# A change to a kernel

A Trainium2 kernel in Tile. Each change is traced through the code before it is run; then its result is given, and at the end why.

## The inputs

From the reference program:

~~~python
D_MODEL = 2048
BATCH = 1
SEQ = 256
DEPTH = 1
CHUNK = 64
HEAD_DIM = 128
D_MIX = D_MODEL
W_A = 6 * HEAD_DIM
W_B = 6 * HEAD_DIM
N_POOL_GROUPS = 4
POOL_WINDOWS = (2, 4, 8, 16)
G_C = HEAD_DIM
W_C = N_POOL_GROUPS * G_C
D_IN_TOT = 3 * W_A + 2 * W_B + W_C
K_SHORT = 3
K_CONFORMER = 31
K_FFN = 3
D_FF = 5632
RMS_EPS = 1e-6
LN_EPS = 1e-5
kernel_name = "hybrid_conv_pool_streaming_trunk"
_drawn_inputs = setup_inputs
def setup_inputs(seed: int = 0) -> dict:
    key = jax.random.key(seed)
    ks = jax.random.split(key, 20)
    f32 = jnp.float32
    nrm = lambda k, shape, scale: jax.random.normal(k, shape, f32) * scale
    gain = lambda k, shape: 1.0 + 0.05 * jax.random.normal(k, shape, f32)
    return {
        "x": jax.random.normal(ks[0], (BATCH, SEQ, D_MODEL), f32),
        "norm_mix_pre": gain(ks[1], (DEPTH, D_MODEL)),
        "norm_mix_post": gain(ks[2], (DEPTH, D_MODEL)),
        "norm_ffn_pre": gain(ks[3], (DEPTH, D_MODEL)),
        "norm_ffn_post": gain(ks[4], (DEPTH, D_MODEL)),
        "w_in": nrm(ks[5], (DEPTH, D_MODEL, D_IN_TOT), D_MODEL ** -0.5),
        "conv_a_w": nrm(ks[6], (DEPTH, K_SHORT, W_A), K_SHORT ** -0.5),
        "conv_b_w": nrm(ks[7], (DEPTH, K_CONFORMER, W_B), K_CONFORMER ** -0.5),
        "conv_b_bias": nrm(ks[8], (DEPTH, W_B), 0.01),
        "ln_b_gain": gain(ks[9], (DEPTH, W_B)),
        "ln_b_bias": nrm(ks[10], (DEPTH, W_B), 0.01),
        "pool_w": nrm(ks[11], (DEPTH, N_POOL_GROUPS, G_C, G_C), G_C ** -0.5),
        "pool_scale": 1.0 + 0.1 * jax.random.normal(ks[12], (DEPTH, W_C), f32),
        "w_out": nrm(ks[13], (DEPTH, D_MIX, D_MODEL), D_MIX ** -0.5),
        "w_up": nrm(ks[14], (DEPTH, D_MODEL, 2 * D_FF), D_MODEL ** -0.5),
        "conv_ffn_w": nrm(ks[15], (DEPTH, K_FFN, 2 * D_FF), K_FFN ** -0.5),
        "conv_ffn_bias": nrm(ks[16], (DEPTH, 2 * D_FF), 0.01),
        "w_down": nrm(ks[17], (DEPTH, D_FF, D_MODEL), D_FF ** -0.5),
    }
def setup_inputs(seed=0):
    import zlib
    import numpy as np
    out = dict(_drawn_inputs(seed))
    spreads = {}
    factors = {'conv_b_bias': 6.861, 'ln_b_gain': 2.693, 'ln_b_bias': 22.232, 'conv_ffn_bias': 6.916}
    for name, (base, spread) in spreads.items():
        noise = np.random.default_rng([zlib.crc32(name.encode()), seed]).standard_normal(out[name].shape)
        drawn = base * np.exp(spread * noise) if base else spread * noise
        out[name] = __import__('jax').numpy.asarray(drawn.astype(out[name].dtype))
    for name, factor in factors.items():
        out[name] = (out[name] * factor).astype(out[name].dtype)
    return out
~~~

## The kernel

This version passes the check below.

~~~python
from contextlib import ExitStack
import concourse.bass as bass
import concourse.tile as tile
from concourse import mybir
from concourse.masks import make_identity
from concourse._compat import with_exitstack
F32 = mybir.dt.float32
F32R = mybir.dt.float32r
BF16 = mybir.dt.bfloat16
AF = mybir.ActivationFunctionType
ALU = mybir.AluOpType
P = 128
T = 256
D = 2048
KD = D // P
N_HEADS = 6
N_POOL = 4
K_B = 31
KF = 44
RMS_EPS = 1e-6
LN_EPS = 1e-5
WINDOWS = (2, 4, 8, 16)
_FIELDS = [
    ("g_mix", KD), ("g_post", KD), ("g_ffn", KD), ("ca", 3 * N_HEADS), ("cb", K_B * N_HEADS),
    ("cbb", N_HEADS), ("lng", N_HEADS), ("lnb", N_HEADS), ("ps", N_POOL), ("cf", 3 * 2 * KF),
    ("cfb", 2 * KF),
]
_AT, _n = {}, 0
for _name, _w in _FIELDS:
    _AT[_name] = _n
    _n += _w
NV = _n
GROUP_IN, GROUP_UP = 4, 8
IN_PAIRS = (
    [("head", i, (18 + i, 24 + i)) for i in range(N_HEADS)]
    + [("pool", g, (30 + g, 31 + g)) for g in range(0, N_POOL, 2)]
    + [
        x
        for i in range(0, N_HEADS, 2)
        for x in (
            ("cv", i, (6 + i, 12 + i)),
            ("cv", i + 1, (7 + i, 13 + i)),
            ("b", i, (i, i + 1)),
        )
    ]
)
IN_ORDER = [m for _, _, pair in IN_PAIRS for m in pair]
OUT_ORDER = [12, 13, 14, 15] + list(range(0, 12))
FREE = 10
OUT_TILES = (
    [(k, m) for k in range(FREE) for m in range(8)]
    + [(k, m) for k in range(FREE) for m in range(8, 12)]
    + [(k, m) for g in (0, 4, 8) for k in range(FREE, KD) for m in range(g, g + 4)]
    + [(k, m) for m in range(12, KD) for k in range(KD)]
)
UP_ORDER = [x for j in range(KF) for x in (j, KF + j)]
NATURAL = list(range(KF))
PAD = 8
AHEAD = 4
SLOT, SPLIT, TAP = 11.2, 4.9, 1.65
LOAD = {"head": 2.8, "pool": 3.2, "cv": 3.2, "b": 2.8}
@with_exitstack
def trunk_kernel(ctx: ExitStack, tc, xt, xr, vec, g_row, pool_w, w_in, w_out, w_up, w_down, out):
    nc = tc.nc
    const = ctx.enter_context(tc.tile_pool(name="const", bufs=1))
    units = ctx.enter_context(tc.tile_pool(name="units", bufs=5))
    psum = ctx.enter_context(tc.tile_pool(name="psum", bufs=3, space=bass.MemoryType.PSUM))
    psmall = ctx.enter_context(tc.tile_pool(name="psmall", bufs=2, space=bass.MemoryType.PSUM))
    stat = ctx.enter_context(tc.tile_pool(name="stat", bufs=2))
    stream = (
        [w_in[i] for i in range(68)]
        + [w_out[i] for i in range(32)]
        + [w_up[i] for i in range(176)]
        + [w_down[i] for i in range(88)]
    )
    raws, parts = {}, {}
    pinned, loading = [True], [True]
    def pin(ins, where=pinned):
        if where[0]:
            tc.keep_in_program_order(ins)
        return ins
    class InOrder:
        def __init__(self, engine):
            self.engine = engine
        def __getattr__(self, name):
            issue = getattr(self.engine, name)
            return lambda *a, **kw: pin(issue(*a, **kw))
    tensor, vector, scalar, gpsimd = (
        InOrder(e) for e in (nc.tensor, nc.vector, nc.scalar, nc.gpsimd)
    )
    def cut(pieces):
        n = 1024 // pieces
        return [slice(c * n, (c + 1) * n) for c in range(pieces)]
    def load(i, pieces=1):
        raws[i] = units.tile([P, 1024], F32, tag="raw", bufs=4, name=f"raw{i}")
        for s in cut(pieces):
            pin(nc.sync.dma_start(raws[i][:, s], stream[i][:, s]), loading)
    def split_hi(i, pieces=1, ahead=None):
        if i not in raws:
            load(i)
        hi = units.tile([P, 1024 + PAD], F32R, tag="whi", name=f"whi{i}")[:, :1024]
        lo = units.tile([P, 1024 + PAD], F32R, tag="wlo", name=f"wlo{i}")[:, :1024]
        parts[i] = (hi, lo)
        for j, s in enumerate(cut(pieces)):
            if ahead:
                ahead(j)
            pin(nc.scalar.activation(hi[:, s], raws[i][:, s], AF.Copy))
    def split_lo(i, pieces=1, ahead=None):
        raw = raws.pop(i)
        hi, lo = parts[i]
        for j, s in enumerate(cut(pieces)):
            if ahead:
                ahead(j)
            pin(nc.vector.tensor_tensor(
                lo[:, s], raw[:, s], hi[:, s].bitcast(F32), ALU.subtract
            ))
    done = [0]
    def ahead(i, fn=None):
        todo = range(done[0], min(i + AHEAD + 1, len(stream)))
        done[0] = max(done[0], todo.stop)
        for j in todo:
            split_hi(j)
            if fn:
                fn()
                fn = None
            split_lo(j)
        if fn:
            fn()
    background, late, waiting = [], [], []
    clock, closed, credit = [0], [False], [0.0]
    def work(cost, fn):
        background.append((cost, fn))
    def later(n, fn, cost=0):
        late.append((clock[0] + n, fn, cost))
    def begin(u):
        clock[0] += 1
        credit[0] = min(credit[0], TAP) + SLOT - SPLIT
        due = [e for e in late if e[0] <= clock[0]]
        for e in due:
            late.remove(e)
            credit[0] -= e[2]
            e[1]()
        ahead(u)
        while waiting:
            evacuate = waiting.pop(0)
            credit[0] -= evacuate[0]
            evacuate[1]()
        while background and not closed[0] and credit[0] >= background[0][0]:
            cost, fn = background.pop(0)
            credit[0] -= cost
            fn()
    def finish_background():
        while background or late:
            while background and not closed[0]:
                background.pop(0)[1]()
            if late:
                late.pop(0)[1]()
    xT = const.tile([P, KD, T], F32, name="xT")
    vec_sb = const.tile([P, NV], F32, name="vec_sb")
    n_first = 3 * KD
    def load_x(k, n):
        src = xt[k // 4][:, (k % 4) * T : (k % 4 + n) * T]
        pin(nc.sync.dma_start(xT[:, k : k + n].rearrange("p k t -> p (k t)"), src), loading)
    load_x(0, 2)
    scalar.dma_start(vec_sb[:, :n_first], vec[:, :n_first])
    load(0, 2)
    for c in range(1, 4):
        load_x(2 * c, 2)
        load(c)
    idle = const.tile([P, P], BF16, name="idle")
    vector.memset(idle, 0.0)
    table = const.tile([P, 1], F32, name="table")
    scalar.activation(table, idle[:, :1], AF.Copy)
    def banks(name):
        return psum.tile([P, 2, 512], F32, tag="mm", name=name)
    def keep_busy(n):
        warm = banks("warm")[:, 0]
        for _ in range(n):
            tc.keep_in_program_order(
                tensor.matmul(
                    warm, idle, idle[:, None, :].to_broadcast([P, 4, P]), start=True, stop=True
                )
            )
    keep_busy(10)
    def v(name, i):
        return vec_sb[:, _AT[name] + i : _AT[name] + i + 1]
    ones = const.tile([P, P], F32, name="ones")
    gpsimd.memset(ones, 1.0)
    ident = const.tile([P, P], F32, name="ident")
    make_identity(nc, ident)
    mhalf = const.tile([P, 2], F32, name="mhalf")
    gpsimd.memset(mhalf, -0.5)
    def rsqrt(ssq, n, count, eps, name):
        m = stat.tile([P, n], F32, tag=f"m{n}", name=f"m_{name}")
        pin(nc.vector.tensor_scalar(m, ssq, 1.0 / count, eps, ALU.mult, ALU.add))
        r = stat.tile([P, n], F32, tag=f"r{n}", name=f"r_{name}")
        gpsimd.tensor_tensor(r, m, mhalf[:, :n], ALU.pow)
        return r
    def squares_by_token(parts_, name):
        ps = psmall.tile([P, 512], F32, tag="small", name=f"ss_{name}")
        cols = [(t, o) for t in parts_ for o in range(0, t.shape[-1], T)]
        for h in range(2):
            for n, (t, o) in enumerate(cols):
                tensor.matmul(
                    ps[:, h : h + 1], t[:, o + h * P : o + (h + 1) * P], ones[:, :1],
                    start=(n == 0), stop=(n == len(cols) - 1),
                )
        return ps[:, :2]
    def token_rsqrt(parts_, count, eps, name):
        return rsqrt(squares_by_token(parts_, name), 2, count, eps, name)
    def over_partitions(r, name):
        ps = psmall.tile([P, 512], F32, tag="small", name=f"bc_{name}")
        for h in range(2):
            tensor.matmul(
                ps[:, h * P : (h + 1) * P], r[:, h : h + 1].to_broadcast([P, P]), ident,
                start=True, stop=True,
            )
        return ps[:, :T]
    def product(ps, w_hi, w_lo, h, opens, last, part=None):
        terms = [(0, w_hi, h[:, 0]), (1, w_hi, h[:, 1]), (2, w_lo, h[:, 0])]
        if part is not None:
            terms = terms[part : part + 1]
        for n, w, x in terms:
            tensor.matmul(
                ps, w, x, start=opens and n == 0, stop=last and n == 2, skip_group_check=True
            )
    def wide_product(ps, w_hi, w_lo, h, opens, last):
        def by_lo():
            tensor.matmul(ps[:, :T], w_lo, h[:, 0], start=False, stop=False)
        if last:
            by_lo()
        tensor.matmul(ps, w_hi, h, start=opens, stop=last)
        if not last:
            by_lo()
    def mm_column(u0, ps, ht, order=NATURAL, wide=False):
        for h in range(2):
            begin(u0 + h)
            whi, wlo = parts.pop(u0 + h)
            for kk in range(8):
                k = 8 * h + kk
                c = slice(kk * P, (kk + 1) * P)
                args = (whi[:, c], wlo[:, c], ht[:, order[k]], k == 0, k == KD - 1)
                if wide:
                    wide_product(ps, *args)
                else:
                    product(ps[:, :T], *args)
    def mm_pair(u0, name, ht, order=NATURAL, wide=False):
        ps = banks(name)
        mm_column(u0, ps[:, 0], ht, order, wide)
        mm_column(u0 + 2, ps[:, 1], ht, order, wide)
        return ps if wide else ps[:, :, :T]
    def mm_group(u0, name, ht, n, before, order=NATURAL):
        pss = []
        for m in range(n // 4):
            ps = banks(f"{name}{m}")
            pss += [ps[:, j].rearrange("p (j t) -> p j t", j=2) for j in range(2)]
        rows = 8 // n
        for u in range(KD // rows):
            for kk in range(rows):
                before(rows * u + kk)
            begin(u0 + u)
            whi, wlo = parts.pop(u0 + u)
            for kk in range(rows):
                k = rows * u + kk
                for part in range(3):
                    for m in range(n):
                        c = slice((kk * n + m) * P, (kk * n + m + 1) * P)
                        product(
                            pss[m // 2][:, m % 2], whi[:, c], wlo[:, c], ht[:, order[k]],
                            k == 0 and m % 2 == 0, k == KD - 1, part,
                        )
        return pss
    def padded(pool, name, **kw):
        t = pool.tile([P, KD, 2 * T + PAD], F32R, name=name, **kw)
        return t[:, :, : 2 * T].rearrange("p k (j t) -> p k j t", j=2)
    def twice(t):
        return t[:, None, :].to_broadcast([P, 2, T])
    with tc.tile_pool(name="mix", bufs=1) as mix, tc.tile_pool(name="mixt", bufs=2) as mixt:
        h1 = padded(const, "h1", tag="ht")
        stats = {}
        yo = mix.tile([P, KD, T], F32, name="yo")
        x_rows = yo.rearrange("p k t -> p (k t)")
        sq_x = stat.tile([P, 2, 2], F32, tag="sq_x", bufs=1, name="sq_x")
        def load_rows(j):
            c = slice(j * 1024, (j + 1) * 1024)
            pin(nc.sync.dma_start(x_rows[:, c], xr[:, c]), loading)
        def square_rows(j):
            c = slice(j * 1024, (j + 1) * 1024)
            scalar.activation(
                x_rows[:, c], x_rows[:, c], AF.Square,
                accum_out=sq_x[:, j // 2, j % 2 : j % 2 + 1],
            )
        def make_hi(k, ht, gain):
            pin(nc.scalar.activation(ht[:, k, 0], xT[:, k], AF.Copy, scale=v(gain, k)))
        def make_lo(k, ht, gain):
            pin(nc.vector.scalar_tensor_tensor(
                ht[:, k, 1], xT[:, k], v(gain, k), ht[:, k, 0].bitcast(F32),
                ALU.mult, ALU.subtract,
            ))
        def step(n):
            ks = (2 * n, 2 * n + 1)
            if n > 3:
                load_x(2 * n, 2)
            if n:
                for k in ks:
                    make_hi(k, h1, "g_mix")
                split_hi(n, 2 if n < 3 else 1)
                for k in ks:
                    make_lo(k, h1, "g_mix")
                split_lo(n, 2 if n < 3 else 1)
            else:
                split_hi(0, 2, ahead=lambda j: make_hi(j, h1, "g_mix"))
                split_lo(0, 2, ahead=lambda j: make_lo(j, h1, "g_mix"))
            if n > 3:
                load_rows(n - 4)
            for j in {5: (0,), 6: (1,), 7: (2, 3)}.get(n, ()):
                square_rows(j)
            done[0] = n + 1
        def scales_a():
            total = stat.tile([P, 2], F32, tag="m2", name="ss_x")
            vector.tensor_reduce(total, sq_x, mybir.AxisListType.X, ALU.add)
            stats["rx"] = rsqrt(total, 2, D, RMS_EPS, "x")
        def start(k):
            if k % 2 == 0:
                for n in range(done[0], min(k // 2 + AHEAD + 1, KD // 2)):
                    step(n)
            if k == 8:
                later(2, scales_a)
                later(6, lambda: token_scales())
            if k == 12:
                pin(nc.sync.dma_start(vec_sb[:, n_first:], vec[:, n_first:]), loading)
        first = mm_group(0, "in", h1, GROUP_IN, start)
        edge = mix.tile([P, N_POOL, 16], F32, name="edge")
        for g, w in enumerate(WINDOWS):
            for t in range(w - 1):
                gpsimd.memset(edge[:, g, t : t + 1], float(w) / (t + 1))
        pw_sb = mix.tile([P, N_POOL, P], F32, name="pw_sb")
        pin(nc.sync.dma_start(pw_sb, pool_w.rearrange("g c d -> c g d")), loading)
        loading[0] = False
        y_t = padded(mix, "y_t")
        glu6 = mix.tile([P, N_HEADS, T], F32, name="glu6")
        acc6 = mix.tile([P, N_HEADS, 2, T], F32, name="acc6")
        totals = [mix.tile([P, T], F32, name=f"lnt{j}") for j in range(2)]
        def token_scales():
            bc = over_partitions(stats["rx"], "x")
            r_bc = mix.tile([P, T], F32, name="r_bc")
            scalar.activation(r_bc, bc, AF.Copy)
            rr_bc = mix.tile([P, T], F32, name="rr_bc")
            scalar.activation(rr_bc, bc, AF.Square)
            stats["r"], stats["rr"] = r_bc, rr_bc
        def keep_hi(k, y):
            scalar.activation(y_t[:, k, 0], y, AF.Copy)
        def keep_lo(k, y):
            vector.tensor_tensor(y_t[:, k, 1], y, y_t[:, k, 0].bitcast(F32), ALU.subtract)
        def keep(k, y):
            keep_hi(k, y)
            keep_lo(k, y)
        def tmp(name):
            return mixt.tile([P, T], F32, tag="t", bufs=7, name=name)
        heads = {}
        def head_glu(i, ps):
            vg = mixt.tile([P, 2, T], F32, tag="vg", name=f"vg{i}")
            vector.tensor_tensor(vg, ps, twice(stats["r"]), ALU.mult)
            scalar.activation(vg[:, 1], vg[:, 1], AF.Sigmoid)
            glu = glu6[:, i]
            gpsimd.tensor_tensor(glu, vg[:, 0], vg[:, 1], ALU.mult)
            acc = [acc6[:, i, j] for j in range(2)]
            cb = lambda s: v("cb", (K_B - 1 - s) * N_HEADS + i)
            def open_():
                scalar.activation(
                    acc[0], glu, AF.Identity, scale=cb(0), bias=v("cbb", i)
                )
                scalar.activation(acc[1], glu, AF.Copy, scale=cb(1))
            def tap(s):
                a, o = acc[s % 2], s - s % 2
                vector.scalar_tensor_tensor(
                    a[:, o:], glu[:, : T - o], cb(s), a[:, o:], ALU.mult, ALU.add
                )
            def close():
                gpsimd.tensor_tensor(
                    acc[0][:, 1:], acc[0][:, 1:], acc[1][:, : T - 1], ALU.add
                )
                if i:
                    a = heads[0][0] if i == 1 else totals[0]
                    gpsimd.tensor_tensor(totals[0], a, acc[0], ALU.add)
            heads[i] = acc
            def enqueue():
                work(0, open_)
                for s in range(2, K_B):
                    work(TAP, lambda s=s: tap(s))
                work(0, close)
            later(1, enqueue)
        def layer_norm():
            acc = [heads[i][0] for i in range(N_HEADS)]
            sq = [heads[i][1] for i in range(N_HEADS)]
            tot = totals
            def mean():
                closed[0] = True
                later(5, mean_product)
            def mean_product():
                ps = psmall.tile([P, 512], F32, tag="small", name="ln_mean")
                tensor.matmul(ps[:, :T], ones, tot[0], start=True, stop=True)
                mu = mix.tile([P, T], F32, name="mu")
                scalar.activation(mu, ps[:, :T], AF.Copy, scale=1.0 / (N_HEADS * P))
                stats["mu"] = mu
                closed[0] = False
            def centre(i):
                vector.tensor_tensor(acc[i], acc[i], stats["mu"], ALU.subtract)
                scalar.activation(sq[i], acc[i], AF.Square)
                if i:
                    a = sq[0] if i == 1 else tot[1]
                    gpsimd.tensor_tensor(tot[1], a, sq[i], ALU.add)
            def variance():
                closed[0] = True
                later(3, variance_product)
            def variance_product():
                stats["rl"] = token_rsqrt([tot[1]], N_HEADS * P, LN_EPS, "ln")
                later(1, spread)
            def spread():
                stats["ln"] = over_partitions(stats["rl"], "ln")
                closed[0] = False
            def finish(i):
                if i < N_HEADS:
                    vector.tensor_tensor(acc[i], acc[i], stats["ln"], ALU.mult)
                    scalar.activation(
                        acc[i], acc[i], AF.Silu, scale=v("lng", i), bias=v("lnb", i)
                    )
                    keep_hi(N_HEADS + i, acc[i])
                if i:
                    keep_lo(N_HEADS + i - 1, acc[i - 1])
            work(0, mean)
            for i in range(N_HEADS):
                work(TAP, lambda i=i: centre(i))
            work(0, variance)
            for i in range(N_HEADS + 1):
                work(2 * TAP, lambda i=i: finish(i))
        def pool_group(g, u):
            w = WINDOWS[g]
            pad = 16
            up = mixt.tile([P, pad + T], F32, tag="up", name=f"up{g}")
            gpsimd.memset(up[:, :pad], 0.0)
            vector.tensor_tensor(up[:, pad:], u, stats["r"], ALU.mult)
            s, step, at = up, 1, 0
            while step < w:
                n = mixt.tile([P, pad + T], F32, tag="t", bufs=7, name=f"win{g}_{step}")
                at += step
                gpsimd.tensor_tensor(
                    n[:, at:], s[:, at:], s[:, at - step : pad + T - step], ALU.add
                )
                s, step = n, 2 * step
            def close():
                vector.tensor_tensor(
                    s[:, pad : pad + w - 1], s[:, pad : pad + w - 1], edge[:, g, : w - 1],
                    ALU.mult,
                )
                pooled = tmp(f"pooled{g}")
                vector.scalar_tensor_tensor(
                    pooled, s[:, pad:], 1.0 / w, up[:, pad:], ALU.mult, ALU.subtract
                )
                later(4, lambda: product(pooled), 2)
            def product(pooled):
                ps = psmall.tile([P, 512], F32, tag="small", name=f"pool{g}")
                tensor.matmul(ps[:, :T], pw_sb[:, g], pooled, start=True, stop=True)
                k = 2 * N_HEADS + g
                scalar.activation(y_t[:, k, 0], ps[:, :T], AF.Copy, scale=v("ps", g))
                vector.scalar_tensor_tensor(
                    y_t[:, k, 1], ps[:, :T], v("ps", g), y_t[:, k, 0].bitcast(F32),
                    ALU.mult, ALU.subtract,
                )
            later(3, close, 3)
        def short_conv(i, ps):
            ca = lambda k: v("ca", k * N_HEADS + i)
            cv = tmp(f"cv{i}")
            vector.tensor_tensor(cv, ps[:, 0], stats["rr"], ALU.mult)
            vector.tensor_tensor(cv, ps[:, 1], cv, ALU.mult)
            a = tmp(f"sa{i}")
            scalar.activation(a, cv, AF.Copy, scale=ca(2))
            stats[f"a{i}"] = a
            def taps():
                for s in (1, 2):
                    vector.scalar_tensor_tensor(
                        a[:, s:], cv[:, : T - s], ca(2 - s), a[:, s:], ALU.mult, ALU.add
                    )
            later(1, taps, 2 * TAP)
        def short_gate(i, ps):
            br = mixt.tile([P, 2, T], F32, tag="vg", name=f"br{i}")
            vector.tensor_tensor(br, ps, twice(stats["r"]), ALU.mult)
            for j in range(2):
                gpsimd.tensor_tensor(br[:, j], br[:, j], stats.pop(f"a{i + j}"), ALU.mult)
            later(2, lambda: [keep(i + j, br[:, j]) for j in range(2)], 2 * TAP)
        def evacuate(kind, i, ps):
            if kind == "head":
                head_glu(i, ps)
                if i == N_HEADS - 1:
                    later(1, layer_norm)
            elif kind == "pool":
                for j in range(2):
                    pool_group(i + j, ps[:, j])
            elif kind == "cv":
                short_conv(i, ps)
            else:
                short_gate(i, ps)
        def wait_for(kind, i, ps):
            waiting.append((LOAD[kind], lambda: evacuate(kind, i, ps)))
        u0 = 8
        for (kind, i, _), ps in zip(IN_PAIRS, first):
            later(2, lambda kind=kind, i=i, ps=ps: wait_for(kind, i, ps))
        for kind, i, _ in IN_PAIRS[GROUP_IN // 2 :]:
            ps = mm_pair(u0, f"in_{kind}{i}", h1)
            u0 += 4
            wait_for(kind, i, ps)
        sum_y = mix.tile([P, 2, T], F32, tag="sum", name="sum_y")
        last_sq = mix.tile([P, T], F32, name="last_sq")
        gx, gy = [mix.tile([P, T], F32, name=f"first_{n}") for n in "xy"]
        def gains_of_first():
            scalar.activation(gx, xT[:, 0], AF.Copy, scale=v("g_ffn", 0))
            scalar.activation(gy, yo[:, 0], AF.Copy, scale=v("g_ffn", 0))
        def out_tiles(m, ps, n=2):
            sq = sum_y
            if m:
                sq = mixt.tile([P, 2, T], F32, tag="sq", name=f"sqy{m}")
            scalar.activation(sq[:, :n], ps[:, :n], AF.Square)
            if m:
                gpsimd.tensor_tensor(sum_y[:, :n], sum_y[:, :n], sq[:, :n], ALU.add)
            for j in range(n):
                scalar.activation(
                    yo[:, m + j], ps[:, j], AF.Copy, scale=v("g_post", m + j)
                )
        def most_squares():
            m = stat.tile([P, 2], F32, tag="m2y", name="m_y15")
            vector.tensor_scalar(
                m, squares_by_token([sum_y.rearrange("p j t -> p (j t)")], "y15"),
                1.0 / D, RMS_EPS, ALU.mult, ALU.add,
            )
            stats["m_y"] = m
        halves = {}
        def out_bank(m):
            if m in halves:
                return
            n = {0: 4, 4: 4, 8: 4, 12: 2, 14: 1, 15: 1}[m]
            ps = banks(f"o{m}").rearrange("p b (j t) -> p (b j) t", j=2)
            for j in range(n):
                halves[m + j] = ps[:, j : j + 1]
                if j % 2 == 0 and n > 1:
                    halves[m + j, m + j + 1] = ps[:, j : j + 2]
        for n in range(0, len(OUT_TILES), 8):
            if OUT_TILES[n][0] == FREE:
                finish_background()
            begin(u0)
            whi, wlo = parts.pop(u0)
            for j, (k, m) in enumerate(OUT_TILES[n : n + 8]):
                if k == 0 and m not in halves:
                    out_bank(m)
                c = slice(j * P, (j + 1) * P)
                product(
                    halves[m][:, 0], whi[:, c], wlo[:, c], y_t[:, OUT_ORDER[k]],
                    k == 0 and (m % 2 == 0 or m == KD - 1), k == KD - 1,
                )
                if k == KD - 1 and m % 2 and m < KD - 2:
                    later(1, lambda m=m: out_tiles(m - 1, halves[m - 1, m]))
                elif k == KD - 1 and m == KD - 2:
                    later(1, lambda m=m: out_tiles(m, halves[m], 1))
                    later(1, gains_of_first)
                    later(2, most_squares)
            u0 += 1
        last = halves[KD - 1][:, 0]
        pin(nc.scalar.activation(last_sq, last, AF.Square))
        m_y = stat.tile([P, 2], F32, tag="m2", name="m_y")
        ps = squares_by_token([last_sq], "y")
        pin(nc.vector.scalar_tensor_tensor(
            m_y, ps, 1.0 / D, stats["m_y"], ALU.mult, ALU.add
        ))
        r = stat.tile([P, 2], F32, tag="r2", name="r_y")
        gpsimd.tensor_tensor(r, m_y, mhalf, ALU.pow)
        keep_busy(5)
        r_y = over_partitions(r, "y")
        keep_busy(4)
        ahead(u0)
        pin(nc.scalar.activation(yo[:, KD - 1], last, AF.Copy, scale=v("g_post", KD - 1)))
        h2 = padded(const, "h2", tag="ht")
        sum_2 = const.tile([P, T], F32, name="sum_2")
        def scale_y(kg, ks=None):
            ks = ks or slice(2 * kg, 2 * kg + 2)
            r = r_y[:, None, :].to_broadcast([P, ks.stop - ks.start, T])
            pin(nc.vector.tensor_tensor(yo[:, ks], yo[:, ks], r, ALU.mult))
        def add_x(kg, ks=None):
            ks = ks or slice(2 * kg, 2 * kg + 2)
            vector.tensor_tensor(xT[:, ks], xT[:, ks], yo[:, ks], ALU.add)
            for k in range(ks.start, ks.stop):
                if k:
                    make_hi(k, h2, "g_ffn")
        def first_row():
            vector.tensor_tensor(gy, gy, r_y, ALU.mult)
            vector.tensor_tensor(h2[:, 0, 0], gx, gy, ALU.add)
            vector.tensor_tensor(gx, gx, gy, ALU.add)
            vector.tensor_tensor(h2[:, 0, 1], gx, h2[:, 0, 0].bitcast(F32), ALU.subtract)
        def parts_of(kg):
            for k in (2 * kg, 2 * kg + 1):
                make_lo(k, h2, "g_ffn")
        def weave(k):
            ahead(u0 + k, lambda: elementwise(k))
        def elementwise(k):
            kg, odd = divmod(k, 2)
            if k == 0:
                first_row()
                for j in (1, 0):
                    scale_y(0, slice(j, j + 1))
                    add_x(0, slice(j, j + 1))
                make_lo(1, h2, "g_ffn")
            if not odd:
                if kg < 7:
                    scale_y(kg + 1)
                    add_x(kg + 1)
            else:
                if kg < 7:
                    parts_of(kg + 1)
                sq = mixt.tile([P, 2, T], F32, tag="sq", name=f"sq2{kg}")
                pin(nc.scalar.activation(sq, xT[:, 2 * kg : 2 * kg + 2], AF.Square))
                for j in range(2):
                    a = (sq[:, 0], sum_2)[kg > 0]
                    if kg or j:
                        gpsimd.tensor_tensor(sum_2, a, sq[:, j], ALU.add)
        first = mm_group(u0, "up", h2, GROUP_UP, weave)
        u0 += 16
    with tc.tile_pool(name="ffn", bufs=1) as ffn, tc.tile_pool(name="ffnt", bufs=2) as ffnt:
        g_hi = ffn.tile([P, KF, T], F32R, name="g_hi")
        g_lo = ffn.tile([P, KF, T], F32R, name="g_lo")
        r2_bc = ffn.tile([P, T], F32, name="r2_bc")
        def scales():
            r_2 = token_rsqrt([sum_2], D, RMS_EPS, "x2")
            later(1, lambda: spread(r_2))
            for i, n in enumerate((1, 2, 4, 6)):
                later(n, lambda i=i: gate(i, first[i]))
        def spread(r_2):
            bc = over_partitions(r_2, "x2")
            pinned[0] = False
            nc.scalar.activation(r2_bc, bc, AF.Copy)
        later(2, scales)
        blocks = {}
        def transpose_blocks(c):
            t = units.tile([P, 4, T], F32, tag="raw", bufs=4, name=f"blocks{c}")
            blocks[c] = t
            tc.keep_in_program_order(nc.vector.transpose(
                t.rearrange("p k t -> p (k t)"),
                xT[:, 4 * c : 4 * c + 4].rearrange("p k t -> p (k t)"),
            ))
        def move_blocks(c, a):
            for b in range(4):
                src = blocks[c].rearrange("p k (h t) -> p (k h) t", h=2)
                dst = xT[:, 4 * c : 4 * c + 4].rearrange("p k (h t) -> p (k h) t", h=2)
                nc.sync.dma_start(
                    dst[32 * b : 32 * b + 32, :, 32 * a : 32 * a + 32],
                    src[32 * a : 32 * a + 32, :, 32 * b : 32 * b + 32],
                )
        def conv3(u, m, name):
            cf = lambda k: v("cf", k * 2 * KF + m)
            a = ffnt.tile([P, T], F32, tag=name, name=f"{name}{m}")
            nc.scalar.activation(a, u, AF.Identity, scale=cf(2), bias=v("cfb", m))
            for s in (1, 2):
                nc.vector.scalar_tensor_tensor(
                    a[:, s:], u[:, : T - s], cf(2 - s), a[:, s:], ALU.mult, ALU.add
                )
            return a
        def gate(j, ps):
            u = ffnt.tile([P, 2, T], F32, tag="u", name=f"u{j}")
            if ps.shape[-1] == T:
                nc.vector.tensor_tensor(u, ps, twice(r2_bc), ALU.mult)
            else:
                nc.scalar.activation(u, ps[:, :, T:], AF.Copy)
                nc.vector.tensor_tensor(u, ps[:, :, :T], u, ALU.add)
                nc.vector.tensor_tensor(u, u, twice(r2_bc), ALU.mult)
            a = conv3(u[:, 0], j, "cg")
            nc.scalar.activation(a, a, AF.Silu)
            b = conv3(u[:, 1], KF + j, "cv")
            nc.gpsimd.tensor_tensor(a, a, b, ALU.mult)
            nc.scalar.activation(g_hi[:, j], a, AF.Copy)
            nc.vector.tensor_tensor(g_lo[:, j], a, g_hi[:, j].bitcast(F32), ALU.subtract)
        n_first = GROUP_UP // 2
        for j in range(n_first, KF):
            ps = mm_pair(u0, f"gv{j}", h2, wide=True)
            u0 += 4
            if j == n_first:
                later(5, lambda ps=ps: gate(n_first, ps))
            elif j == n_first + 1:
                later(2, lambda ps=ps: gate(n_first + 1, ps))
            else:
                gate(j, ps)
            if 8 <= j < 32:
                c, at = divmod(j - 8, 6)
                if at == 0:
                    transpose_blocks(c)
                elif at < 5:
                    move_blocks(c, at - 1)
        tail_sb = const.tile([P, 4, D], F32, tag="ht", name="tail_sb")
        yg = [tail_sb[:, h] for h in range(2)]
        g_post, junk = tail_sb[:, 2], tail_sb[:, 3]
        nc.scalar.dma_start(g_post, g_row.to_broadcast([P, D]))
        ssq = [stat.tile([P, 4], F32, name=f"ssq{h}", tag=f"ssq{h}") for h in range(2)]
        def mm_rows(u, kg, pss, halves=(0, 1)):
            ahead(u)
            whi, wlo = parts[u]
            for j in range(2):
                k = 2 * kg + j
                w1, w2 = whi[:, j * 512 : (j + 1) * 512], wlo[:, j * 512 : (j + 1) * 512]
                for h in halves:
                    s = slice(h * P, (h + 1) * P)
                    nc.tensor.matmul(pss[h], g_hi[:, k, s], w1, start=(k == 0), stop=False)
                    nc.tensor.matmul(pss[h], g_hi[:, k, s], w2, start=False, stop=False)
                    nc.tensor.matmul(pss[h], g_lo[:, k, s], w1, start=False, stop=(k == KF - 1))
        def square_block(nb, h, ps):
            c = slice(nb * 512, (nb + 1) * 512)
            nc.scalar.activation(
                junk[:, c], ps, AF.Square, accum_out=ssq[h][:, nb : nb + 1]
            )
        def gain_block(nb, h, ps):
            c = slice(nb * 512, (nb + 1) * 512)
            nc.vector.tensor_tensor(yg[h][:, c], ps, g_post[:, c], ALU.mult)
        n_kg = KF // 2
        tail = 4
        for nb in range(4):
            pair = banks(f"d{nb}")
            ps = [pair[:, 0], (banks(f"d{nb}b") if nb == 3 else pair)[:, 1]]
            for kg in range(n_kg - (tail if nb == 3 else 0)):
                mm_rows(u0 + nb * n_kg + kg, kg, ps)
            if nb < 3:
                for h in range(2):
                    square_block(nb, h, ps[h])
                    gain_block(nb, h, ps[h])
        mean3 = []
        for h in range(2):
            s = stat.tile([P, 1], F32, tag="s1", name=f"s{h}")
            nc.vector.tensor_reduce(s, ssq[h][:, :3], mybir.AxisListType.X, ALU.add)
            m = stat.tile([P, 1], F32, tag="m3", name=f"mean3{h}")
            nc.vector.tensor_scalar(m, s, 1.0 / D, RMS_EPS, ALU.mult, ALU.add)
            mean3.append(m)
        def x2(h, k, n):
            return xT[:, k : k + n, h * P : (h + 1) * P]
        def by_tile(t):
            return t.rearrange("p (k c) -> p k c", c=P)
        def rows(h, k, n):
            return out[h * P : (h + 1) * P, k * P : (k + n) * P]
        def add_up(h, k, n, r):
            c = slice(k * P, (k + n) * P)
            y = by_tile(yg[h][:, c])
            nc.vector.scalar_tensor_tensor(y, y, r, x2(h, k, n), ALU.mult, ALU.add)
            nc.sync.dma_start(rows(h, k, n), yg[h][:, c])
        diag = stat.tile([P, P], F32, tag="diag", bufs=1, name="diag")
        for h in range(2):
            for kg in range(n_kg - tail, n_kg):
                mm_rows(u0 + 3 * n_kg + kg, kg, ps, (h,))
            by_te = ((11, 3), (14, 2)) if h else ()
            sums = []
            for k, n in by_te:
                t = psmall.tile([P, 512], F32, tag="small", name=f"sum{k}")[:, : n * P]
                nc.tensor.matmul(by_tile(t), ident, x2(h, k, n), start=True, stop=False)
                sums.append(t)
            square_block(3, h, ps[h])
            m = stat.tile([P, 1], F32, tag="m1", name=f"m_f{h}")
            nc.vector.tensor_scalar(
                m, ssq[h][:, 3:4], 1.0 / D, mean3[h], ALU.mult, ALU.add
            )
            r = stat.tile([P, 1], F32, tag="r1", name=f"r_f{h}")
            nc.gpsimd.tensor_tensor(r, m, mhalf[:, :1], ALU.pow)
            gain_block(3, h, ps[h])
            if h:
                nc.scalar.activation(diag, ident, AF.Copy, scale=r)
            for k, n in ((0, 2), (2, 4), (6, 5)) if h else ((0, 4), (4, 4), (8, 4), (12, 4)):
                add_up(h, k, n, r)
            for (k, n), t in zip(by_te, sums):
                c = slice(k * P, (k + n) * P)
                nc.tensor.matmul(t, diag, yg[h][:, c], start=False, stop=True)
                nc.scalar.activation(yg[h][:, c], t, AF.Copy)
            if h:
                nc.scalar.dma_start(rows(h, 11, 5), yg[h][:, 11 * P :])
def _lay_out(np, i):
    f = np.ascontiguousarray
    x = i["x"].reshape(T, D)
    xt = f(x.reshape(T, 4, 4, P).transpose(1, 3, 2, 0).reshape(4, P, 4 * T))
    cols = lambda a, n: a.reshape(-1, n, P).transpose(2, 0, 1).reshape(P, -1)
    vec = f(np.concatenate([
        cols(i["norm_mix_pre"][0], KD), cols(i["norm_mix_post"][0], KD),
        cols(i["norm_ffn_pre"][0], KD), cols(i["conv_a_w"][0], N_HEADS),
        cols(i["conv_b_w"][0], N_HEADS), cols(i["conv_b_bias"][0], N_HEADS),
        cols(i["ln_b_gain"][0], N_HEADS), cols(i["ln_b_bias"][0], N_HEADS),
        cols(i["pool_scale"][0], N_POOL), cols(i["conv_ffn_w"][0], 2 * KF),
        cols(i["conv_ffn_bias"][0], 2 * KF),
    ], axis=1))
    def by_columns(w, order, group):
        t = w.reshape(KD, P, -1, P)
        n = 8 // group
        head = t[:, :, order[:group]].reshape(KD // n, n, P, group, P).transpose(0, 2, 1, 3, 4)
        tail = t[:, :, order[group:]].reshape(2, 8, P, -1, P).transpose(3, 0, 2, 1, 4)
        return f(np.concatenate([head.reshape(-1, P, 1024), tail.reshape(-1, P, 1024)]))
    def by_tiles(w, tiles, rows):
        t = w.reshape(KD, P, KD, P)
        t = np.stack([t[rows[k], :, m] for k, m in tiles])
        return f(t.reshape(-1, 8, P, P).transpose(0, 2, 1, 3).reshape(-1, P, 1024))
    w_down = i["w_down"][0].reshape(KF // 2, 2, P, 4, 512).transpose(3, 0, 2, 1, 4)
    return {
        "xt": xt, "xr": f(x.reshape(2, P, D).transpose(1, 0, 2).reshape(P, 2 * D)), "vec": vec, "g_row": f(i["norm_ffn_post"]), "pool_w": f(i["pool_w"][0]),
        "w_in": by_columns(i["w_in"][0], IN_ORDER, GROUP_IN),
        "w_out": by_tiles(i["w_out"][0], OUT_TILES, OUT_ORDER),
        "w_up": by_columns(i["w_up"][0], UP_ORDER, GROUP_UP),
        "w_down": f(w_down.reshape(88, P, 1024)),
    }
def kernel(**inputs):
    import numpy as np
    import concourse.bacc as bacc
    from concourse.bass_utils import run_bass_kernel_spmd as run
    laid = _lay_out(np, {k: np.asarray(a) for k, a in inputs.items()})
    nc = bacc.Bacc("TRN2", target_bir_lowering=False, num_devices=1)
    args, arrays = [], {}
    for name, a in laid.items():
        arrays[f"in_{name}"] = a
        args.append(nc.dram_tensor(f"in_{name}", a.shape, mybir.dt.from_np(a.dtype), kind="ExternalInput").ap())
    args.append(nc.dram_tensor("out_0", (T, D), F32, kind="ExternalOutput").ap())
    with tile.TileContext(nc, schedule_with_timeline_sim=True) as tc:
        trunk_kernel(tc, *args)
    r = run(nc, [arrays], core_ids=[0])
    return np.asarray(r.results[0]["out_0"]).reshape(1, T, D)
~~~

## The check

Each version is built for the chip and then run in the instruction-level simulator with its race detector on. The run must end, and the outputs must be finite and agree with the reference within bounds. A version can fail by a data race, a semaphore race, a deadlock, NaN or inf, wrong values, a read of memory that it has not written, or a refusal by the build. The simulator fills memory that was never written with NaN and refuses most reads of bytes that still belong to an earlier tile. Tile gives a tile its slot at its first write; tiles of one tag take their slots in the order in which the code first writes them, while other ready work may be reordered; a deadlock over slots is found when the kernel is built.

## Change 1, to the kernel above

~~~diff
--- before.py
+++ after.py
@@ -249,11 +249,14 @@
         mm_column(u0, ps[:, 0], ht, order, wide)
         mm_column(u0 + 2, ps[:, 1], ht, order, wide)
         return ps if wide else ps[:, :, :T]
-    def mm_group(u0, name, ht, n, before, order=NATURAL):
-        pss = []
-        for m in range(n // 4):
-            ps = banks(f"{name}{m}")
-            pss += [ps[:, j].rearrange("p (j t) -> p j t", j=2) for j in range(2)]
+    def pairs_of_columns(name):
+        ps = banks(name)
+        return [ps[:, j].rearrange("p (j t) -> p j t", j=2) for j in range(2)]
+    def mm_group(u0, name, ht, n, before, order=NATURAL, begun=()):
+        pss = list(begun)
+        while len(pss) < n // 2:
+            pss += pairs_of_columns(f"{name}{len(pss) // 2}")
+        n_begun = 2 * len(begun)
         rows = 8 // n
         for u in range(KD // rows):
             for kk in range(rows):
@@ -263,7 +266,7 @@
             for kk in range(rows):
                 k = rows * u + kk
                 for part in range(3):
-                    for m in range(n):
+                    for m in range(0 if k else n_begun, n):
                         c = slice((kk * n + m) * P, (kk * n + m + 1) * P)
                         product(
                             pss[m // 2][:, m % 2], whi[:, c], wlo[:, c], ht[:, order[k]],
@@ -509,12 +512,16 @@
             ps = mm_pair(u0, f"in_{kind}{i}", h1)
             u0 += 4
             wait_for(kind, i, ps)
-        sum_y = mix.tile([P, 2, T], F32, tag="sum", name="sum_y")
-        last_sq = mix.tile([P, T], F32, name="last_sq")
-        gx, gy = [mix.tile([P, T], F32, name=f"first_{n}") for n in "xy"]
+        sum_y, last_sq = acc6[:, 0], glu6[:, 4]
+        gained = [[glu6[:, 2 * k + n] for n in range(2)] for k in range(2)]
+        gained_parts = [mix.tile([P, 2, T], F32R, name=f"parts_{n}") for n in "xy"]
         def gains_of_first():
-            scalar.activation(gx, xT[:, 0], AF.Copy, scale=v("g_ffn", 0))
-            scalar.activation(gy, yo[:, 0], AF.Copy, scale=v("g_ffn", 0))
+            for k in range(2):
+                for t, src in zip(gained[k], (xT, yo)):
+                    scalar.activation(t, src[:, k], AF.Copy, scale=v("g_ffn", k))
+            for t, g in zip(gained_parts, gained[0]):
+                scalar.activation(t[:, 0], g, AF.Copy)
+                vector.tensor_tensor(t[:, 1], g, t[:, 0].bitcast(F32), ALU.subtract)
         def out_tiles(m, ps, n=2):
             sq = sum_y
             if m:
@@ -526,13 +533,8 @@
                 scalar.activation(
                     yo[:, m + j], ps[:, j], AF.Copy, scale=v("g_post", m + j)
                 )
-        def most_squares():
-            m = stat.tile([P, 2], F32, tag="m2y", name="m_y15")
-            vector.tensor_scalar(
-                m, squares_by_token([sum_y.rearrange("p j t -> p (j t)")], "y15"),
-                1.0 / D, RMS_EPS, ALU.mult, ALU.add,
-            )
-            stats["m_y"] = m
+        def add_halves():
+            gpsimd.tensor_tensor(sum_y[:, 0], sum_y[:, 0], sum_y[:, 1], ALU.add)
         halves = {}
         def out_bank(m):
             if m in halves:
@@ -560,24 +562,30 @@
                     later(1, lambda m=m: out_tiles(m - 1, halves[m - 1, m]))
                 elif k == KD - 1 and m == KD - 2:
                     later(1, lambda m=m: out_tiles(m, halves[m], 1))
+                    later(1, add_halves)
                     later(1, gains_of_first)
-                    later(2, most_squares)
             u0 += 1
         last = halves[KD - 1][:, 0]
         pin(nc.scalar.activation(last_sq, last, AF.Square))
+        ps = squares_by_token([sum_y[:, 0], last_sq], "y")
         m_y = stat.tile([P, 2], F32, tag="m2", name="m_y")
-        ps = squares_by_token([last_sq], "y")
-        pin(nc.vector.scalar_tensor_tensor(
-            m_y, ps, 1.0 / D, stats["m_y"], ALU.mult, ALU.add
-        ))
+        pin(nc.vector.tensor_scalar(m_y, ps, 1.0 / D, RMS_EPS, ALU.mult, ALU.add))
         r = stat.tile([P, 2], F32, tag="r2", name="r_y")
         gpsimd.tensor_tensor(r, m_y, mhalf, ALU.pow)
-        keep_busy(5)
+        by_y, begun = pairs_of_columns("by_y"), pairs_of_columns("up0")
+        def first_products(pss, act):
+            whi, wlo = parts[u0]
+            for m in range(4):
+                c = slice(m * P, (m + 1) * P)
+                product(pss[m // 2][:, m % 2], whi[:, c], wlo[:, c], act, m % 2 == 0, False)
+        first_products(begun, gained_parts[0])
         r_y = over_partitions(r, "y")
-        keep_busy(4)
+        first_products(by_y, gained_parts[1])
         ahead(u0)
         pin(nc.scalar.activation(yo[:, KD - 1], last, AF.Copy, scale=v("g_post", KD - 1)))
         h2 = padded(const, "h2", tag="ht")
+        ry_first = units.tile([P, 4, T], F32, tag="raw", bufs=4, name="ry_first")
+        ry_first = ry_first.rearrange("p (j n) t -> p j n t", n=2)
         sum_2 = const.tile([P, T], F32, name="sum_2")
         def scale_y(kg, ks=None):
             ks = ks or slice(2 * kg, 2 * kg + 2)
@@ -586,14 +594,16 @@
         def add_x(kg, ks=None):
             ks = ks or slice(2 * kg, 2 * kg + 2)
             vector.tensor_tensor(xT[:, ks], xT[:, ks], yo[:, ks], ALU.add)
-            for k in range(ks.start, ks.stop):
-                if k:
+            if kg:
+                for k in range(ks.start, ks.stop):
                     make_hi(k, h2, "g_ffn")
-        def first_row():
-            vector.tensor_tensor(gy, gy, r_y, ALU.mult)
-            vector.tensor_tensor(h2[:, 0, 0], gx, gy, ALU.add)
-            vector.tensor_tensor(gx, gx, gy, ALU.add)
-            vector.tensor_tensor(h2[:, 0, 1], gx, h2[:, 0, 0].bitcast(F32), ALU.subtract)
+        def first_rows():
+            for k in range(2):
+                gx, gy = gained[k]
+                vector.tensor_tensor(gy, gy, r_y, ALU.mult)
+                vector.tensor_tensor(h2[:, k, 0], gx, gy, ALU.add)
+                vector.tensor_tensor(gx, gx, gy, ALU.add)
+                vector.tensor_tensor(h2[:, k, 1], gx, h2[:, k, 0].bitcast(F32), ALU.subtract)
         def parts_of(kg):
             for k in (2 * kg, 2 * kg + 1):
                 make_lo(k, h2, "g_ffn")
@@ -602,25 +612,35 @@
         def elementwise(k):
             kg, odd = divmod(k, 2)
             if k == 0:
-                first_row()
-                for j in (1, 0):
-                    scale_y(0, slice(j, j + 1))
-                    add_x(0, slice(j, j + 1))
-                make_lo(1, h2, "g_ffn")
+                first_rows()
             if not odd:
                 if kg < 7:
                     scale_y(kg + 1)
                     add_x(kg + 1)
+                if k == 2:
+                    scale_y(0)
+                    add_x(0)
+                elif k == 4:
+                    for j in range(2):
+                        scalar.activation(ry_first[:, j], by_y[j], AF.Copy)
+                        vector.tensor_tensor(
+                            ry_first[:, j], ry_first[:, j], twice(r_y), ALU.mult
+                        )
             else:
                 if kg < 7:
                     parts_of(kg + 1)
-                sq = mixt.tile([P, 2, T], F32, tag="sq", name=f"sq2{kg}")
-                pin(nc.scalar.activation(sq, xT[:, 2 * kg : 2 * kg + 2], AF.Square))
-                for j in range(2):
-                    a = (sq[:, 0], sum_2)[kg > 0]
-                    if kg or j:
-                        gpsimd.tensor_tensor(sum_2, a, sq[:, j], ALU.add)
-        first = mm_group(u0, "up", h2, GROUP_UP, weave)
+                if kg:
+                    squares(kg)
+                if kg == 1:
+                    squares(0)
+        def squares(kg):
+            sq = mixt.tile([P, 2, T], F32, tag="sq", name=f"sq2{kg}")
+            pin(nc.scalar.activation(sq, xT[:, 2 * kg : 2 * kg + 2], AF.Square))
+            for j in range(2):
+                a = (sq[:, 0], sum_2)[kg != 1 or j > 0]
+                if kg != 1 or j:
+                    gpsimd.tensor_tensor(sum_2, a, sq[:, j], ALU.add)
+        first = mm_group(u0, "up", h2, GROUP_UP, weave, begun=begun)
         u0 += 16
     with tc.tile_pool(name="ffn", bufs=1) as ffn, tc.tile_pool(name="ffnt", bufs=2) as ffnt:
         g_hi = ffn.tile([P, KF, T], F32R, name="g_hi")
@@ -663,7 +683,10 @@
             return a
         def gate(j, ps):
             u = ffnt.tile([P, 2, T], F32, tag="u", name=f"u{j}")
-            if ps.shape[-1] == T:
+            if j < 2:
+                nc.vector.tensor_tensor(u, ps, ry_first[:, j], ALU.add)
+                nc.vector.tensor_tensor(u, u, twice(r2_bc), ALU.mult)
+            elif ps.shape[-1] == T:
                 nc.vector.tensor_tensor(u, ps, twice(r2_bc), ALU.mult)
             else:
                 nc.scalar.activation(u, ps[:, :, T:], AF.Copy)
~~~

### Trace

1. Inventory, in diff order.
 - `pairs_of_columns` and `begun` in `mm_group`: PSUM tag "mm"; columns already begun are skipped at k = 0.
 - Range start `0 if k else n_begun`: loop over m.
 - `sum_y`, `last_sq`, `gained` become views of `acc6` and `glu6`; two new F32R tiles `parts_x`, `parts_y` are added in `mix`.
 - `most_squares` is replaced by `add_halves`; the `m_y` arithmetic becomes one `tensor_scalar`.
 - Two `keep_busy` calls are replaced by `first_products` into `begun` and `by_y`.
 - `ry_first`: a new tile under tag "raw", bufs 4.
 - `add_x`, `first_rows`, `elementwise`: rows 0 and 1 are handled early, and group 0's update moves to k = 2.
 - `squares(kg)`: a new helper for the running sum in `sum_2`, called in the order 1, 0, 2, ...
 - `gate`: j < 2 adds `ry_first`.

2. `mm_group` with begun. `pss = list(begun)` holds 2 banks. The `while len(pss) < n // 2` loop with n = 8 adds one tile, "up1", giving 4 entries. `n_begun` = 4, so at k = 0 m runs 4..7, with starts at m = 4 and 6. At k = 1 and at k = 15, m runs 0..7. For "in", begun is empty: n = 4, one tile, n_begun = 0, as before. The indices hold.

3. Do the begun banks open correctly? In `first_products`, m = 0 starts bank 0, and m = 1 has `start` false, so it overwrites its cleared columns and then adds. The Trainium skill's PSUM page states exactly this idiom: the start flag clears the whole 2 KiB bank's bits, and a later group on disjoint columns overwrites. m = 2 and 3 repeat it in the second bank. `by_y` never gets `stop`, but the same page says that flag has no observable effect on hardware. The matmuls carry `skip_group_check=True`.

4. Weights for `first_products`: `parts[u0]`. u0 is 100 after 68 + 32 units. The last `begin(99)` ran `ahead(99)`, which splits through unit 103. Unit 100 is therefore present and is popped only later, in `mm_group`. Its first four blocks are UP_ORDER columns 0, 44, 1, 45, the pairs of gates 0 and 1.

5. Slots of "mm", bufs 3. The first writes come in the order up0, by_y, up1, after o12, o14, o15. The o12 and o14 slots are released by `out_tiles` at the `begin` of unit 99. The o15 slot is released by the `yo[:, KD - 1]` activation, which precedes the writes of up1. `by_y` is released by the `ry_first` copies at k = 4, so gv4 gets a slot. No cycle appears.

6. Algebra of the split row. Row 0 is gx + r_y·gy. `begun` receives W·gx and `by_y` receives W·gy; `ry_first[:, j]` is `by_y[j]` times `twice(r_y)`, and `gate` adds it before `r2_bc`. Columns 4..7 use `h2[:, 0]`, which `first_rows` fills, and row 1 uses `h2[:, 1]`, filled likewise. The values agree. One operand of each `tensor_tensor` is in PSUM (`r_y`, or `ps`) and the other is in SBUF, which the PSUM page allows.

7. Aliased views. `acc6[:, 0]` has shape [P, 2, T], matching `sum_y`. `out_tiles(0)` writes it after `finish_background()` has issued every `finish(i)`. `gained` takes `glu6` 0..3 and `last_sq` takes 4, so they are disjoint. Last trips of the late list: `out_tiles(14)` adds into half 0, then `add_halves` folds half 1, in list order in the same `begin`. `squares_by_token([sum_y[:, 0], last_sq], "y")` therefore covers tiles 0..15. `mix` loses 5 KiB and gains 4 KiB.

8. `ry_first` in "raw". At k = 4, `ahead(u0 + 4, ...)` loads and splits hi of unit 108, then runs `elementwise`. The four slots then hold units 105..108 in code order, and `split_lo(105)` stands earlier, so a slot frees. It is held until gate 1, leaving three slots in circulation, from a free pool. This closes on the split calls that come first.

9. `elementwise` order. k = 0: `first_rows`, `scale_y(1)`, `add_x(1)`. k = 1: `parts_of(1)`, and since kg = 0 no squares are taken. k = 2: group 2, then `scale_y(0)`, `add_x(0)`; `if kg:` omits `make_hi`, whose rows `first_rows` already wrote. k = 3: `parts_of(2)`, `squares(1)`, then `squares(0)`. So the first contribution to `sum_2` comes from `squares(1)`.

10. Who initialises `sum_2`? The lines are `a = (sq[:, 0], sum_2)[kg != 1 or j > 0]` and `if kg != 1 or j:`.
 - kg = 1, j = 0: the condition is False, and the add is skipped.
 - kg = 1, j = 1: `kg != 1` is False, `j > 0` is True, so the index is True and `a = sum_2`. The instruction is `sum_2 = sum_2 + sq[:, 1]`.
 - The branch choosing `sq[:, 0]` is selected only in the trip that is skipped.
 
 In the old code, `(sq[:, 0], sum_2)[kg > 0]` at kg = 0, j = 1 chose `sq[:, 0]`, so the first add wrote `sum_2` without reading it.

11. Is there any earlier write of `sum_2`? It is created by `const.tile([P, T], F32, name="sum_2")`, and the printed code has no memset or other output to it; the only writer is the `gpsimd.tensor_tensor(sum_2, a, sq[:, j], ALU.add)` in `squares`. So its first access reads it before any write, and `sq[:, 0]` of group 1 (row 2) is also lost. The bytes would be the NaN fill, which would travel through `token_rsqrt([sum_2], ...)` into `r2_bc` and every gate.

12. Remaining places: `squares(0)` and kg = 2..7 take `sum_2` for both j, which is correct for accumulation but inherits the fault. `gate` for j = 2, 3 is unchanged in its arithmetic.

13. Weighing. Everything else traced holds; the read of `sum_2` before its first write happens on every schedule, since it is chosen by Python values. The fault met first is that read itself; NaN downstream is its consequence and the dropped row comes after. The forecast is a failure by a read of never-written memory, with NaN as the other way it could be reported.

Verdict before the run: it reads memory that it has not written, or goes out of bounds (chance of passing: 3 in 100).

### Result

The version read memory that it had not written, or went out of bounds.

~~~text
RuntimeError: Attempt to read data for sbuf tensor sum_2_3753 (id: 398) accessed memory that's uninitialized
~~~

## Trying a fix

Steps 10 and 11 found this fault: the uninitialized sbuf tensor `sum_2_3753` (id 398) is `sum_2`, read by the add at kg = 1, j = 1. The selector must depend on kg alone, so that this first add takes `sq[:, 0]` and writes `sum_2` without reading it.

~~~diff
--- before.py
+++ after.py
@@ -638,5 +638,5 @@
             pin(nc.scalar.activation(sq, xT[:, 2 * kg : 2 * kg + 2], AF.Square))
             for j in range(2):
-                a = (sq[:, 0], sum_2)[kg != 1 or j > 0]
+                a = (sq[:, 0], sum_2)[kg != 1]
                 if kg != 1 or j:
                     gpsimd.tensor_tensor(sum_2, a, sq[:, j], ALU.add)
~~~

At kg = 1, j = 1 the index becomes False, so the add writes both squares of group 1 into `sum_2`; groups 0 and 2 to 7 then add both of theirs, which makes all 16 rows. No tile or slot changes. The remaining risk is a fault hidden behind the read: `by_y` is copied out although none of its matmuls has `stop` set, and the `gate` sums were not yet compared. Both look sound in the code, so a pass is likely. Chance of passing: 88 in 100.

The patched version passed the check.

The run confirms that `sum_2` is now written before it is read, and that reading `by_y` with no `stop` set and the `gate` sums pass; the patched version was not run on a chip. The patch cures the fault and gives up nothing. The cause's "must depend on kg alone" is false: j = 0 is skipped at kg = 1, so `[kg != 1 or j == 0]` would make the same adds.

## Why change 1 failed

The rule comes from the message and the check: an add may not read bytes never written, so the first add that is executed on a running sum has to take both operands from elsewhere, unless the sum was written before, as by a memset to zero. Before the change `[kg > 0]` ensured this, because group 0 came first and its add at j = 1 took `sq[:, 0]`.

By the code, a chip would be harmed as well: the sum would begin from leftover SBUF bytes and miss row 2's squares, and it feeds `r2_bc`, which scales every gate.

The trace in hindsight. Step 10 decided it by evaluating the condition for kg = 1 at both j, and step 11 by finding no other writer of `sum_2`; the message confirms both.

Two statements of the trace are wrong. Step 6's "One operand of each `tensor_tensor` is in PSUM" is too wide: `vector.tensor_tensor(h2[:, k, 0], gx, gy, ALU.add)`, for one, takes both from SBUF, which is allowed too. Step 5: "The o12 and o14 slots are released by `out_tiles` at the `begin` of unit 99". The last 64 tiles are units 92 to 99, two units per m, so m = 13 ends in unit 95 and m = 14 in unit 97. With `later(1, ...)` the releases fall at the begins of units 96 and 98. The finding is untouched.

The patched version, which differs from the failing one only in the choice of `a`, settles for the simulator the doubts on slots, begun banks and aliased views.

To carry over. When a change reorders the calls that feed a running sum, evaluate the index that picks its first operand together with the guard that skips a trip, for the new first group and each j, and confirm that the first executed add does not read the accumulator, or that something has written the accumulator before it.
